# A change to a kernel

A Trainium2 kernel in raw Bass. Each change is traced through the code before it is run; then its result is given, and at the end why.

## The inputs

From the reference program:

~~~python
D_MODEL = 1024
BATCH = 1
SEQ = 256
DEPTH = 2
N_A = DEPTH // 2
N_B = DEPTH - N_A
HEAD_DIM = 64
CHUNK = 128
N_SG = 12
SG_WIDTH = N_SG * HEAD_DIM
DIL_PAIRS = ((128, 1), (512, 4), (2048, 16))
HEADS_PER_DIL = 4
N_DIL_HEADS = HEADS_PER_DIL * len(DIL_PAIRS)
DIL_Q_WIDTH = N_DIL_HEADS * HEAD_DIM
DIL_OUT_WIDTH = HEADS_PER_DIL * HEAD_DIM
N_MEM = 256
MEM_HEADS = 4
MEM_WIDTH = MEM_HEADS * HEAD_DIM
N_EXPERTS = 16
N_EXPERT_GROUPS = 4
EXPERTS_PER_GROUP = N_EXPERTS // N_EXPERT_GROUPS
TOP_K = 2
D_EXPERT = 1024
MOE_BLOCK = 128
ALPHA = (2 * DEPTH) ** 0.25
BETA = (8 * DEPTH) ** -0.25
LN_EPS = 1e-5
ATT_SCALE = 1.0 / math.sqrt(HEAD_DIM)
RET_HEADS = 8
RET_DK = 64
RET_DV = 128
RET_CHUNK = 128
RET_THETA = 10000.0
DSA_HEADS = 8
DSA_DIM = 64
ROT_DIM = DSA_DIM // 4
ROPE_THETA = 500000.0
IDX_HEADS = 4
IDX_DIM = 64
TOPK_MAX = 256
Q_BLOCK = 128
RWKV_HEADS = 8
RWKV_DIM = 64
DECAY_LORA = 64
AAA_LORA = 64
GATE_LORA = 128
RWKV_GN_EPS = 64e-5
D_FF = 2816
RMS_EPS = 1e-6
def setup_inputs(seed=0):
    out = dict(first_inputs(seed))
    for name, value in second_inputs(seed + 1).items():
        if name != "x":
            out[name + "_2"] = value
    return out
def setup_inputs(seed=0):
    import zlib
    import numpy as np
    out = dict(_drawn_inputs(seed))
    spreads = {}
    factors = {'sg_ln_g': 7.659,
     'sg_ln_b': 3.231,
     'norm_ffa_2': 2.7,
     'rwkv_w2_2': 8.0,
     'rwkv_a0_2': 2.848,
     'rwkv_k_k_2': 26.378,
     'rwkv_k_a_2': 5.21,
     'rwkv_ln_w_2': 16.819,
     'rwkv_ln_b_2': 23.986,
     'norm_ffb_2': 4.198,
     'norm_final_2': 22.842}
    for name, (base, spread) in spreads.items():
        noise = np.random.default_rng([zlib.crc32(name.encode()), seed]).standard_normal(out[name].shape)
        drawn = base * np.exp(spread * noise) if base else spread * noise
        out[name] = __import__('jax').numpy.asarray(drawn.astype(out[name].dtype))
    for name, factor in factors.items():
        out[name] = (out[name] * factor).astype(out[name].dtype)
    return out
~~~

## The kernel

This version passes the check below. Parts that the changes do not touch are left out, as marked.

~~~python
from contextlib import ExitStack
import math
import numpy as np
import concourse.bass as bass
from concourse import mybir
F32 = mybir.dt.float32
F32R = mybir.dt.float32r
I32 = mybir.dt.int32
ALU = mybir.AluOpType
ACT = mybir.ActivationFunctionType
AX = mybir.AxisListType
P = 128
D = 1024
KC = D // P
SEQ = 256
T = SEQ // P
LAYERS = 2
HD = 64
SG = 768
N_SG = SG // HD
DIL_HEADS, DIL_OUT = 12, 4
DILATIONS = (1, 4, 16)
DIL_WINDOW = 128
MEM_HEADS, MEM_W = 4, 256
EXPERTS, GROUPS = 16, 4
# ... lines 26 to 28 left out
RH, RDV = 8, 128
# ... lines 30 to 37 left out
SCALE = 1.0 / math.sqrt(HD)
# ... lines 39 to 42 left out
SLOTS = 8
RAW, HIGHS = 5, 3
EXPERT_SLOTS = 12
BANKS = 4
BLK = 256
# ... lines 48 to 59 left out
PV_STEP = P // LAYERS
# ... lines 61 to 76 left out
def constants():
# ... lines 78 to 93 left out
    two = {}
# ... lines 95 to 130 left out
class Counter:
    def __init__(self, semaphore, step=1, start=0):
        self.semaphore, self.step, self.n, self.base = semaphore, step, start, 0
    def value(self, n):
        v = n * self.step
        return v if isinstance(self.base, int) and self.base == 0 else self.base + v
    def next(self, k=1):
        self.n += k
        return self.value(self.n)
    def peek(self):
        return self.value(self.n + 1)
class Ring:
    def __init__(self, size):
        self.size, self.n, self.rounds = size, 0, 0
    def take(self):
        place, turn = self.n % self.size, self.n // self.size
        self.n += 1
        return place, turn
    def value(self, turn, step=1):
        v = turn * step
        return v if isinstance(self.rounds, int) and self.rounds == 0 else self.rounds * step + v
def build(nc, a, out, regions=("A", "moe0", "B", "moe1", "two"), layers_two=LAYERS):
    (c1_at, _), (c2_at, _) = constants()
    NC = max(max(v[1] for v in c1_at.values()), max(v[1] for v in c2_at.values()))
    with ExitStack() as ctx:
        def sb(name, shape, dt=F32):
            return ctx.enter_context(nc.sbuf_tensor(name, shape, dt))
        def sem(name):
            return ctx.enter_context(nc.semaphore(name))
# ... lines 160 to 165 left out
        X = sb("x_tok", [P, T, D])
        XT, XH = sb_twice("x_chan", [P, KC, SEQ])
# ... lines 168 to 170 left out
        ARENA = 21760
        W, W_parts = sb_twice("arena", [P, ARENA])
        ps = ctx.enter_context(nc.psum_tensor("psum", [P, 8, 512], F32))
        def view(at, *shape, of=W):
            size = int(np.prod(shape))
            assert at + size <= ARENA, (at, shape)
            v = of[:, at:at + size]
            if len(shape) == 2:
                v = v.rearrange("p (a b) -> p a b", b=shape[1])
            elif len(shape) == 3:
                v = v.rearrange("p (a b c) -> p a b c", b=shape[1], c=shape[2])
            elif len(shape) == 4:
                v = v.rearrange("p (a b c d) -> p a b c d", b=shape[1], c=shape[2], d=shape[3])
            return v
        class Layout:
            def __init__(self, at=0):
                self.at = at
            def __call__(self, *shape, of=W):
                v = view(self.at, *shape, of=of)
                self.at += int(np.prod(shape))
                return v
        def tab(at, name, *shape):
            lo, hi = at[name]
            v = C[:, lo:hi]
            if shape:
                v = v.rearrange("p (a b) -> p a b", b=shape[-1])
            return v
        ident = tab(c1_at, "ident")
        def stage_semaphores(tag, slots):
            return ([sem(f"piece_full{b}{tag}") for b in range(BANKS)],
                    [sem(f"piece_free{b}{tag}") for b in range(BANKS)],
                    [sem(f"slot_loaded{s}{tag}") for s in range(slots)],
# ... lines 203 to 209 stand in the diff
            nonlocal s_full, s_free, s_slot, s_acc_full, s_acc_free, s_used, s_v2p, s_a2p, s_v2a, s_a2v
            s_full, s_free, s_slot, s_acc_full, s_acc_free, s_used, s_v2p, s_a2p, s_v2a, s_a2v = semaphores
        s_aj = sem("sum_job_used")
        s_result = sem("result_in_x")
        s_nb = sem("passes_known")
        s_hi, s_split = sem("high_parts"), sem("weights_split")
        s_gates = sem("gates_full")
        s_half = sem("expert_rows_used")
        s_x, s_root_known = sem("tokens_ready"), sem("token_roots")
        s_exp = sem("sparse_exponentials")
        s_room = sem("arena_free_for_experts")
        s_routed = sem("channels_read_by_router")
        s_first = [sem(f"first_rows_loaded{i}") for i in range(4)]
        s_load = {n: sem(f"loaded_{n}") for n in
                  ("norms", "x", "mem", "tables1", "tables2", "ident", "sgw", "router", "brouter", "gb", "rows", "lora", "w0")}
        s_out = sem("stored")
        block = ctx.enter_context(nc.Block())
        class Engine:
            def __init__(self, eng, name):
                self.e, self.name = eng, name
                self.jobs, self.pieces = Ring(RING_OF["A"]), Ring(BANKS)
                self.next_high, self.in_high = 0, {}
                self.c = {k: Counter(s) for k, s in
                          (("acc", s_acc_full), ("accf", s_acc_free), ("v2p", s_v2p), ("a2p", s_a2p),
                           ("v2a", s_v2a), ("a2v", s_a2v), ("nb", s_nb), ("aj", s_aj),
                           ("hi", s_hi), ("split", s_split),
                           ("gates", s_gates), ("half", s_half), ("x", s_x), ("root", s_root_known), ("exp", s_exp))}
                for k, s in s_load.items():
                    self.c["l_" + k] = Counter(s, 16)
            def stage(self, name):
                use(SEMS[name])
                self.jobs, self.pieces = Ring(RING_OF[name]), Ring(BANKS)
                self.next_high, self.in_high = 0, {}
                for k in ("acc", "accf", "v2p", "a2p", "v2a", "a2v"):
# ... lines 244 to 297 left out
            def skip(self, k=1):
                self.pieces.n += k
            def take(self):
                return self.pieces.take()[0]
            def filled(self):
                return self.pieces.value((self.pieces.n - 1) // BANKS + 1)
            def emptied(self):
                return self.pieces.value((self.pieces.n - 1) // BANKS + 1)
            def read_out(self, n):
                return self.pieces.value(n // BANKS + 2)
        class Tensor(Engine):
            def pad(self):
                while self.pieces.n % BANKS:
                    b = self.take()
                    self.e.wait_ge(s_free[b], self.emptied())
# ... lines 313 to 315 left out
            def mm(self, *args, **kw):
                return nc.tensor.matmul(*args, **kw)
            def transposes(self, blocks):
                b = self.take()
                self.e.wait_ge(s_free[b], self.emptied())
                for lo, src, rows, cols in blocks:
                    last = nc.tensor.transpose(ps[0:cols, b, lo:lo + rows], src, ident[0:rows, 0:rows])
                last.then_inc(s_full[b], 1)
                return b
# ... lines 325 to 328 left out
            def gemm_tok(self, act, kc=KC, n=BLK, col=0, width=None, slot=None, first_inc=None):
                if slot is None:
                    slot = self.job()
                    self.e.wait_ge(s_slot[slot], self.landed())
                b = self.take()
                self.e.wait_ge(s_free[b], self.emptied())
                width = width or n
                w = ring[:, slot, :kc * width].rearrange("p (k n) -> p k n", n=width)
                for t in range(T):
                    for k in range(kc):
                        last = self.mm(ps[:, b, t * BLK:t * BLK + n], act[:, k, t * P:(t + 1) * P],
                                       w[:, k, col:col + n], start=(k == 0), stop=(k == kc - 1))
                        if first_inc and t == 0 and k == 0:
                            last.then_inc(first_inc, 1)
                last.then_inc(s_full[b], 1)
                return slot
            def gemm_chan(self, act, ready=None):
                slot = self.job()
                self.e.wait_ge(s_slot[slot], self.landed())
                b = self.take()
                self.e.wait_ge(s_free[b], self.emptied())
# ... lines 350 to 357 left out
        class Stream(Engine):
# ... lines 359 to 363 left out
            def wait_slot(self, held=()):
# ... lines 365 to 373 left out
            def load(self, src, n, width):
                s, r = self.jobs.take()
                self.wait_slot(() if self.before is None else (EXPERT_SLOTS - SLOTS + s,))
# ... lines 377 to 392 left out
        class Relay(Engine):
            def freed(self, jobs=1, pieces=1):
                for _ in range(pieces):
                    b, r = self.pieces.take()
                self.e.wait_ge(s_full[b], self.pieces.value(r + 1))
                self.jobs.n += jobs
                self.e.sem_inc(s_used, jobs)
            def pad(self):
# ... lines 401 to 403 left out
                if k:
                    b, r = (self.pieces.n - 1) % BANKS, (self.pieces.n - 1) // BANKS
                    self.e.wait_ge(s_full[b], self.pieces.value(r + 1))
# ... lines 407 to 411 left out
            def sync(self):
                self.e.drain()
# ... lines 414 to 423 left out
        small = sb("small", [P, 1152])
        tiny_at = [0]
        def tiny(*shape):
            size = int(np.prod(shape))
            lo = tiny_at[0]
            tiny_at[0] += size
            assert tiny_at[0] <= 1152
            r = small[:, lo:lo + size]
            if len(shape) == 2:
                r = r.rearrange("p (a b) -> p a b", b=shape[1])
            elif len(shape) == 3:
                r = r.rearrange("p (a b c) -> p a b c", b=shape[1], c=shape[2])
            return r
# ... lines 437 to 439 left out
        QM, MK0, MV0 = lay(2, SEQ), lay(2, SEQ), lay(T, MEM_W)
        PRB = lay(DIL_HEADS, T, SEQ)
        PTR = lay(2, T, SEQ)
        CAT, CAT_H = view(lay.at, KC, SEQ), lay(KC, SEQ, of=W_parts)
# ... lines 444 to 447 left out
        QT, KT, VV = lay(6, SEQ), lay(6, SEQ), lay(T, SG)
        SBUFF, BIAS = lay(2, T, SEQ), lay(2, T, SEQ)
        lay = Layout(after_mem)
        EXPERT_ROWS = [view(13568 + i * 2 * D, 2, D) for i in range(EXPERT_SLOTS - SLOTS)] + \
            [ring[:, i, :].rearrange("p (k n) -> p k n", n=D) for i in range(SLOTS)]
        FIRST_ROWS = [view(0, 2, D), view(8960, 2, D), view(11008, 2, D),
                      XT.rearrange("p c n -> p (c n)").rearrange("p (k n) -> p k n", n=D)]
        XG, PM, PG, PGT = lay(KC, P), lay(T, P), lay(T, P), lay(SEQ)
        SILU, HG, HT, YD = lay(2, 2 * BLK), lay(D), lay(KC, P), lay(D)
        LSUM, MX, NMX, RCP = (tiny(DIL_HEADS, T) for _ in range(4))
        ST, MVAR, RSTD = tiny(T, 12, 6)[:, :, 0:4, :], tiny(T, 2), tiny(T)
        EPS, LNEPS, READY = tiny(1), tiny(1), tiny(1)
        SGB = tiny(N_SG)
        NORMS = (("ln1_g", 0), ("ln1_b", 0), ("ln1_g", 1), ("ln1_b", 1), ("ln2_g", 0), ("ln2_b", 0))
        NORM_COLS = tiny(len(NORMS) * KC)
        NORM_ROWS = sb("norm_rows", [len(NORMS) * KC, P])
        TOP2, LOW2, BEST = tiny(T * GROUPS, 2), tiny(T * GROUPS, 2), tiny(T * GROUPS)
        SGBR = sb("sg_bias_rows", [N_SG, P])
        WR = sb("router_weights", [P, KC, EXPERTS])
        BR = tiny(EXPERTS)
        LG, PR, SEL, E01, GATES, POS, PSEL = (tiny(T, EXPERTS) for _ in range(7))
        GSUM, PAIR = tiny(T, 12), tiny(T, 4)
        WORK, WORK2, TOP = tiny(T, 24), tiny(T, 24), tiny(T, 8)
        CNT = tiny(8)
        POS2, GT2 = tiny(T, 2), tiny(T, 2)
        LSE, LW = tiny(DIL_HEADS, T), tiny(DIL_HEADS, T)
        LM, LS4 = tiny(DIL_OUT, T), tiny(DIL_OUT, T)
# ... lines 475 to 480 stand in the diff
            return ps[:, b, :].rearrange("p (t n) -> p t n", n=BLK)
        def rows_of(h):
            return slice((h % 2) * HD, (h % 2) * HD + HD)
        pe, v, s, g, sp = (Tensor(nc.tensor, "pe"), Lanes(nc.vector, "v"), Lanes(nc.scalar, "s"),
                           Relay(nc.gpsimd, "g"), Stream(nc.sync, "sp"))
        def norm_col(name, l):
            i = NORMS.index((name, l)) * KC
            return NORM_COLS[:, i:i + KC]
        def copy_channels(en, mine, dst, n_chunks, gain=None, bias=None):
            for i, c in enumerate(range(0, n_chunks, 2)):
# ... lines 491 to 496 left out
                for j in range(m):
                    src, o = ps[:, b, j * SEQ:(j + 1) * SEQ], dst[:, c + j, :]
                    if gain is not None:
                        if mine:
                            last = nc.vector.tensor_scalar(o, src, gain[:, c + j:c + j + 1], bias[:, c + j:c + j + 1],
                                                           ALU.mult, ALU.add)
                        else:
                            last = nc.scalar.activation(o, src, ACT.Identity, scale=gain[:, c + j:c + j + 1],
                                                        bias=bias[:, c + j:c + j + 1])
# ... lines 506 to 510 left out
        def pe_turn_tokens(src=H, ready=None):
            entry = pe.pieces.n
            banks = [pe.take() for _ in range(KC // 2)]
            for t in range(T):
                pe.e.wait_ge(ready or s_v2p, pe.c["x" if ready else "v2p"].next())
                for i, b in enumerate(banks):
                    if t == 0:
                        pe.e.wait_ge(s_free[b], pe.pieces.value((entry + i) // BANKS + 1))
# ... lines 519 to 525 left out
        def chunk_ready(entry, k):
            if k % 2 == 0:
                pe.e.wait_ge(s_free[(entry + k // 2) % BANKS], pe.read_out(entry + k // 2))
        def pe_scores(heads, q, k, first_inc=None):
            for h in heads:
                b = pe.take()
                pe.e.wait_ge(s_free[b], pe.emptied())
                for t in range(T):
                    last = pe.mm(ps[:, b, t * SEQ:(t + 1) * SEQ], q(h)[:, t * P:(t + 1) * P], k(h),
                                 start=True, stop=True)
                    if first_inc and h == heads[0] and t == 0:
                        last.then_inc(first_inc, 1)
                last.then_inc(s_full[b], 1)
        def v_scores(heads, probs, bias=None):
            for h in heads:
                b = v.take()
                v.e.wait_ge(s_full[b], v.filled())
                if bias is None:
                    nc.vector.tensor_reduce(MX[:, h, :], heads2(b), AX.X, ALU.max)
                    v.sync()
                    nc.vector.tensor_scalar(NMX[:, h, :], MX[:, h, :], -SCALE, None, ALU.mult).then_inc(s_v2a, 1)
                    continue
                more = bias(h)
                if h != heads[0] and h != heads[1]:
                    v.e.wait_ge(s_a2v, v.c["a2v"].next())
                i = heads.index(h) % 2
                nc.vector.scalar_tensor_tensor(BUF["scores"][:, i], heads2(b), SCALE, more, ALU.mult, ALU.add).then_inc(s_free[b], 1)
# ... lines 553 to 555 left out
                nc.vector.tensor_scalar(NMX[:, h, :], MX[:, h, :], -1.0, None, ALU.mult).then_inc(s_v2a, 1)
            if bias is not None:
                v.e.wait_ge(s_a2v, v.c["a2v"].next(2))
            else:
                for n in range(v.pieces.n - len(heads), v.pieces.n):
                    v.e.wait_ge(s_free[(n) % BANKS], v.read_out(n))
        def s_scores(heads, probs, bias=False):
            for h in heads:
                if bias:
                    s.skip()
                    s.e.wait_ge(s_v2a, s.c["v2a"].next())
                    i = heads.index(h) % 2
                    for t in range(T):
                        last = nc.scalar.activation(probs[:, h, t, :], BUF["scores"][:, i, t, :], ACT.Exp,
                                                    bias=NMX[:, h, t:t + 1], accum_out=LSUM[:, h, t:t + 1])
                    last.then_inc(s_a2v, 1)
                else:
                    b = s.take()
                    s.e.wait_ge(s_full[b], s.filled())
                    s.e.wait_ge(s_v2a, s.c["v2a"].next())
                    for t in range(T):
                        last = nc.scalar.activation(probs[:, h, t, :], ps[:, b, t * SEQ:(t + 1) * SEQ], ACT.Exp,
                                                    bias=NMX[:, h, t:t + 1], scale=SCALE,
                                                    accum_out=LSUM[:, h, t:t + 1])
                    last.then_inc(s_free[b], 1)
        def v_normalise(heads, probs, factor):
            v.sync()
            for h in heads:
                for t in range(T):
                    last = nc.vector.tensor_scalar(probs[:, h, t, :], probs[:, h, t, :],
                                                   factor[:, h, t:t + 1], None, ALU.mult)
                last.then_inc(s_v2p, 1)
        def pe_values(heads, probs, val, out_head, first, final, bank0=4):
            if first:
                pe.e.wait_ge(s_acc_free, pe.c["accf"].next())
# ... lines 591 to 594 left out
            def values(h, i, n):
                pe.e.wait_ge(s_free[(n) % BANKS], pe.read_out(n))
                o = out_head(h)
                at = ps[rows_of(o), bank0 + (o // 2) // 2, ((o // 2) % 2) * SEQ:((o // 2) % 2 + 1) * SEQ]
                for jt in range(T):
                    last = pe.mm(at, val(h, jt), BUF["ptr"][:, i % 2, jt, :], start=(jt == 0 and o not in done_in),
                                 stop=(jt == T - 1 and done_in.get(o, 0) == total[o] - 1))
                done_in[o] = done_in.get(o, 0) + 1
                return last
            held = None
            for i, h in enumerate(heads):
                pe.e.wait_ge(s_v2p, pe.c["v2p"].next())
# ... lines 607 to 610 left out
                held = (h, i, pe.pieces.n - 1)
            last = values(*held)
            if final:
                last.then_inc(s_acc_full, 1)
        def s_values(heads):
            for i, h in enumerate(heads):
                b = s.take()
                s.e.wait_ge(s_full[b], s.filled())
                nc.scalar.activation(BUF["ptr"][:, i % 2], heads2(b), ACT.Copy).then_inc(s_free[b], 1)
        def v_norm(buf, n, eps, gain=None, bias=None):
# ... lines 621 to 676 left out
        mem_q = lambda h: QM[rows_of(h), h // 2, :]
        def mem_k(l):
            return lambda h: MK[l][rows_of(h), h // 2, :]
        def mem_v(l):
            return lambda h, jt: MV[l][:, jt, h * HD:(h + 1) * HD]
        MH = list(range(MEM_HEADS))
        def copy_piece(en, dst):
            b = en.take()
            en.e.wait_ge(s_full[b], en.filled())
            if en is s:
                nc.scalar.activation(dst, heads2(b), ACT.Copy).then_inc(s_free[b], 1)
            else:
                nc.vector.tensor_copy(dst, heads2(b)).then_inc(s_free[b], 1)
        def v_take_acc(dst):
            v.e.wait_ge(s_acc_full, v.c["acc"].next())
            nc.vector.tensor_copy(dst, ps[:, 4, :].rearrange("p (c n) -> p c n", n=SEQ)).then_inc(s_acc_free, 1)
# ... lines 693 to 721 left out
        def pe_a():
# ... lines 723 to 728 left out
            entry = pe.pieces.n
# ... lines 730 to 734 left out
            q_piece = pe.pieces.n - 1
# ... lines 736 to 741 left out
            pe.e.wait_ge(s_free[(q_piece) % BANKS], pe.read_out(q_piece))
            pe_scores(MH, mem_q, mem_k(0))
            pe.e.wait_ge(s_v2p, pe.c["v2p"].next())
            for i in range(3):
                b = pe.take()
                pe.e.wait_ge(s_free[b], pe.emptied())
# ... lines 748 to 754 left out
            pe.e.wait_ge(s_v2p, pe.c["v2p"].next())
            pe.to_channels(UG, 6)
            for n in range(3):
                pe.e.wait_ge(s_free[(pe.pieces.n - 1 - n) % BANKS], pe.read_out(pe.pieces.n - 1 - n))
            pe.e.wait_ge(s_acc_free, pe.c["accf"].peek())
            for n in range(4):
                pe_tok((CAT_H, CAT_L), first_inc=None if n else s_room)
            pe.e.wait_ge(s_free[(pe.pieces.n - 1) % BANKS], pe.read_out(pe.pieces.n - 1))
        def s_a():
            s.e.dma_start(C[:, 0:P], a["tables1"][:, 0:P]).then_inc(s_load["ident"], 16)
            s.e.dma_start(H[:, :, :], a["mem"].rearrange("(t p) n -> p t n", p=P)).then_inc(s_load["mem"], 16)
            s.e.dma_start(X[:, :, :], a["x"].rearrange("(t p) n -> p t n", p=P)).then_inc(s_load["x"], 16)
# ... lines 767 to 775 left out
            for i in range(2 * SG // BLK):
# ... lines 777 to 779 left out
                nc.scalar.activation(UG[:, :, i * BLK:(i + 1) * BLK], heads2(b), ACT.Gelu).then_inc(s_free[b], 1)
# ... lines 781 to 797 left out
        def v_a():
# ... lines 799 to 845 left out
            v.e.wait_ge(s_acc_full, v.c["acc"].next())
# ... lines 847 to 849 left out
            nc.vector.tensor_tensor(CAT_L[:, 6:8, :], mem_out, f32(CAT_H[:, 6:8, :]), ALU.subtract).then_inc(s_acc_free, 1)
            v_low(CAT_L, CAT_H, None, 6)
            v_residual_and_stats(lambda i: i < 2 and v_part_low())
        def g_a():
            g.skip(4)
            g.freed()
            g.skip(4)
            for _ in range(1 + 7):
                g.freed()
            g.skip(4)
            g.freed()
            g.skip(4 + 3)
            g.freed()
            g.skip(4 + 3)
            for _ in range(4):
                g.freed()
        def sp_a():
# ... lines 867 to 869 left out
            sp.blocks(a["w_in_a"], 0, (RAW - 2) * BLK)
            sp.e.dma_start(C[:, P:a["tables1"].shape[1]], a["tables1"][:, P:]).then_inc(s_load["tables1"], 16)
            sp.e.dma_start(SGW[:, :, :], a["sg_w"].rearrange("g p q -> p g q")).then_inc(s_load["sgw"], 16)
            sp.e.dma_start(SGBR[:, :], a["sg_b"]).then_inc(s_load["sgw"], 16)
            sp.e.dma_start(WR[:, :, :], a["w_router"].rearrange("(k p) n -> p k n", p=P)).then_inc(s_load["router"], 16)
            sp.e.dma_start(BR[:, :], a["b_router"].partition_broadcast(P)).then_inc(s_load["brouter"], 16)
            for i, (name, l) in enumerate(NORMS):
                sp.e.dma_start(NORM_ROWS[i * KC:(i + 1) * KC, :], a[name][l:l + 1, :].rearrange("o (c p) -> (o c) p", p=P))\
                    .then_inc(s_load["norms"], 16)
            sp.blocks(a["w_in_a"], (RAW - 2) * BLK, 2 * SG + MEM_W)
# ... lines 880 to 927 stand in the diff
            v.stage("B")
# ... lines 929 to 948 stand in the diff
            v.sync()
            by = [LSE[:, d * 4:(d + 1) * 4, :] for d in range(3)]
            nc.vector.tensor_tensor(LM[:, :, :], by[0], by[1], ALU.max)
            v.sync()
            nc.vector.tensor_tensor(LM[:, :, :], LM[:, :, :], by[2], ALU.max)
            v.sync()
# ... lines 955 to 960 stand in the diff
            v.sync()
# ... lines 962 to 991 stand in the diff
            sp.stage("B")
            sp.blocks(a["w_in_b"], 0, DIL_HEADS * HD + MEM_W)
            sp.blocks(a["w_k_shared"], 0, SG)
            sp.blocks(a["w_v_shared"], 0, SG)
            for c in (0, 512):
                sp.load(a["w_out_b"][:, c:c + 512], 4, 512)
        def later_pairs(en):
            en.e.wait_ge(s_nb, en.c["nb"].next())
            more = en.e.value_load(NPASS[0:1, 0:1], min_val=0, max_val=SEQ // CAP - 1)
# ... lines 1001 to 1006 left out
        def pe_moe(l):
            pe.stage(f"moe{l}")
            entry = pe_turn_tokens(X)
# ... lines 1010 to 1012 left out
            pe.e.wait_ge(s_free[b], pe.emptied())
            for t in range(T):
                for k in range(KC):
                    if t == 0:
                        chunk_ready(entry, k)
# ... lines 1018 to 1020 left out
            pe.e.wait_ge(s_acc_free, pe.c["accf"].next())
# ... lines 1022 to 1025 left out
            pe.e.wait_ge(s_v2p, pe.c["v2p"].next())
            b = pe.take()
            pe.e.wait_ge(s_free[b], pe.emptied())
# ... lines 1029 to 1036 left out
            def two_pieces():
                opened = [pe.take() for _ in range(2)]
                for b in opened:
                    pe.e.wait_ge(s_free[b], pe.emptied())
                return opened
            def step(j, opened, act, first=None):
                rows = []
                for e in range(2):
                    if first is None:
                        slot = pe.job()
                        pe.e.wait_ge(s_slot[slot], pe.landed())
# ... lines 1048 to 1062 left out
            def gather(i):
                b = pe.take()
                pe.e.wait_ge(s_free[b], pe.emptied())
# ... lines 1066 to 1071 left out
            def read(piece):
                pe.e.wait_ge(s_free[piece % BANKS], pe.read_out(piece))
# ... lines 1074 to 1086 left out
            def down(last):
                up_piece = pe.pieces.n - 2
                pe.e.wait_ge(s_v2p, pe.c["v2p"].next())
                gathered = [] if last else [gather(0)]
                turned = []
# ... lines 1092 to 1111 left out
                if last:
                    for half in range(2):
                        read(down_piece + half)
                    for t in range(T):
                        scatter(t, 0)
                        scatter(t, 1).then_inc(s_acc_full, 1)
# ... lines 1118 to 1123 left out
            pe.e.wait_ge(s_v2p, pe.c["v2p"].next())
# ... lines 1125 to 1160 left out
        def v_moe(l):
# ... lines 1162 to 1190 left out
            of = SEL.rearrange("p t (g j) -> p (t g) j", g=GROUPS)
# ... lines 1192 to 1373 left out
        AH, AL, XL = (lay(n, SEQ, of=W_parts) for n in (D_FF // P, D_FF // P, KC))
# ... lines 1375 to 1382 left out
        RVT, RGT, QKT, STM, RO = lay(T, D), lay(T, D), lay(KC, SEQ), lay(4, 384), lay(T, D)
# ... lines 1384 to 1393 left out
        WR_, WK_, LR, WA, KKN, LWT, PI, IPI = (lay(4, SEQ), lay(4, SEQ), lay(2, SEQ), lay(4, SEQ), lay(4, SEQ),
# ... lines 1395 to 1397 left out
        VCM = lay(4, SEQ)
# ... lines 1399 to 1405 left out
        YO, SST = lay(4, SEQ), lay(4, HD)
# ... lines 1407 to 1411 left out
        lo = 8192 + (1 + 1 + 1 + 2 + 2 + 3) * 1024
        XTM = view(lo, 2 * WH, CH)
        def pv(name, n=None):
            lo = PV_AT[name]
# ... lines 1416 to 1424 left out
        def s_rate(t):
# ... lines 1426 to 1428 left out
            nc.scalar.activation(RSTD[:, t:t + 1], SS[:, t:t + 1], ACT.Sqrt, bias=EPS[:, :],
                                 scale=1.0 / D).then_inc(s_root_known, 1)
# ... lines 1431 to 1433 left out
        def f32(x):
            return x.bitcast(F32)
        def s_part_high(in_h=False):
            sl = s.job()
            buf, before = s.high(in_h)
            s.e.wait_ge(s_slot[sl], s.landed())
            if before:
                s.e.wait_ge(s_used, RAW + before)
            nc.scalar.activation(HIGH[buf], ring[:, sl, :], ACT.Copy).then_inc(s_hi, 1)
        def v_part_low(in_h=False):
            sl = v.job()
            buf, _ = v.high(in_h)
            v.e.wait_ge(s_hi, v.c["hi"].next())
            nc.vector.tensor_tensor(ring_parts[:, sl, :], ring[:, sl, :], f32(HIGH[buf]), ALU.subtract).then_inc(s_split, 1)
        def pe_parts(n, in_h=False):
            pe.e.wait_ge(s_split, pe.c["split"].next())
            sl = pe.job()
            buf, _ = pe.high(in_h)
            return [x.rearrange("p (k n) -> p k n", n=n) for x in (HIGH[buf], ring_parts[:, sl, :])]
# ... lines 1453 to 1461 left out
        def products(out, lhs, rhs, start, stop):
            pe.mm(out, lhs[0], rhs[0], start=start, stop=False)
            pe.mm(out, lhs[0], rhs[1], start=False, stop=False)
            return pe.mm(out, lhs[1], rhs[0], start=False, stop=stop)
        def pe_tok(act, entry=None, first_inc=None):
# ... lines 1467 to 1478 left out
        def pe_chan(act, entry=None):
            w = pe_parts(BLK)
            b = pe.take()
            pe.e.wait_ge(s_free[b], pe.emptied())
            for j in range(2):
                for k in range(KC):
                    if entry is not None and j == 0:
                        chunk_ready(entry, k)
                    last = products(ps[:, b, j * SEQ:(j + 1) * SEQ], [x[:, k, j * P:(j + 1) * P] for x in w],
                                    [x[:, k, :] for x in act], k == 0, k == KC - 1)
            last.then_inc(s_full[b], 1)
        def s_high(dst, gain, n_chunks=KC):
            for c in range(0, n_chunks, 2):
                b = s.take()
                s.e.wait_ge(s_full[b], s.filled())
                for j in range(2):
                    last = nc.scalar.activation(dst[:, c + j, :], ps[:, b, j * SEQ:(j + 1) * SEQ], ACT.Copy,
                                                scale=1.0 if gain is None else gain[:, c + j:c + j + 1])
                last.then_inc(s_a2v, 1)
        def v_low(dst, high, gain, n_chunks=KC):
# ... lines 1499 to 1512 left out
        def pe_ffn():
            entry = pe_turn_tokens(X, s_x)
            pe.e.wait_ge(s_acc_free, pe.c["accf"].next())
            done = [0]
# ... lines 1517 to 1567 left out
        def s_ffn(gain, ahead=None):
# ... lines 1569 to 1590 left out
        def v_ffn(gain, ahead=None):
# ... lines 1592 to 1594 left out
            for i in range(FF_STEPS):
# ... lines 1596 to 1599 left out
                banks = []
# ... lines 1601 to 1617 left out
                hi, lo = AH[:, 2 * i:2 * i + 2, :], AL[:, 2 * i:2 * i + 2, :]
# ... lines 1619 to 1657 left out
        def s_load_rows():
            at = 0
            for name, n in PV_ROWS.items():
                for l in range(LAYERS):
                    lo = l * PV_STEP + at
# ... lines 1663 to 1705 left out
        def pe_merge_sparse(n):
            pe_tok((XH, XLM))
            sparse_slot[0] = pe.gemm_tok(YTS, kc=4, col=(n % 2) * BLK, width=2 * BLK,
                                         slot=sparse_slot[0] if n % 2 else None)
# ... lines 1710 to 1932 left out
            def score(h):
                pe_scores([h], lambda h: DCT[rows_of(h), h // 2, :], dkey)
            def turned(h):
                pe.e.wait_ge(s_exp, pe.c["exp"].next())
                pe.transposes([(jt * SEQ + t * P, DPRB[:, h, t, jt * P:(jt + 1) * P], P, P)
                               for jt in range(T) for t in range(T)])
                return pe.pieces.n - 1
            def values(h, n):
                pe.e.wait_ge(s_free[n % BANKS], pe.read_out(n))
                for jt in range(T):
                    last = pe.mm(ps[rows_of(h), 4 + h // 4, (h // 2 % 2) * SEQ:(h // 2 % 2 + 1) * SEQ], DTV[:, jt, :],
                                 DPTR[:, h % 2, jt, :], start=(jt == 0), stop=(jt == T - 1))
                return last
# ... lines 1946 to 1964 left out
            def exponential(h):
                s.e.wait_ge(s_v2a, s.c["v2a"].next())
                for t in range(T):
                    last = nc.scalar.activation(DPRB[:, h, t, :], DSB[:, h % 2, t, :], ACT.Exp, bias=NMX[:, h, t:t + 1],
                                                accum_out=LSUM[:, h, t:t + 1])
                last.then_inc(s_exp, 1)
# ... lines 1971 to 2016 left out
            def softmax_head(h):
                b = v.take()
                v.e.wait_ge(s_full[b], v.filled())
                if h >= 2:
                    v.e.wait_ge(s_exp, v.c["exp"].next())
                nc.vector.scalar_tensor_tensor(DSB[:, h % 2], heads2(b), SCALE, MASK[:, :, :],
                                               ALU.mult, ALU.add).then_inc(s_free[b], 1)
                v.sync()
                nc.vector.tensor_reduce(MX[:, h, :], DSB[:, h % 2], AX.X, ALU.max)
                v.sync()
                nc.vector.tensor_scalar(NMX[:, h, :], MX[:, h, :], -1.0, None, ALU.mult).then_inc(s_v2a, 1)
# ... lines 2028 to 2719 left out
    (_, tables1), (_, tables2) = constants()
# ... lines 2721 to 2738 left out
~~~

## The check

Each version is built for the chip and then run in the instruction-level simulator with its race detector on. The run must end, and the outputs must be finite and agree with the reference within bounds. A version can fail by a data race, a semaphore race, a deadlock, NaN or inf, wrong values, a read of memory that it has not written, or a refusal by the build. The simulator fills memory that was never written with NaN and refuses most reads of bytes that still belong to an earlier tile.

## Change 1, to the kernel above

~~~diff
--- before.py
+++ after.py
@@ -203,7 +203,7 @@
                     sem("acc_full" + tag), sem("acc_free" + tag), sem("slots_used" + tag),
                     sem("vector_to_tensor" + tag), sem("scalar_to_tensor" + tag),
                     sem("vector_to_scalar" + tag), sem("scalar_to_vector" + tag))
-        RING_OF = {"A": RAW, "moe0": EXPERT_SLOTS, "B": SLOTS, "moe1": EXPERT_SLOTS, "two": RAW}
+        RING_OF = {"A": RAW, "moe0": EXPERT_SLOTS, "B": RAW, "moe1": EXPERT_SLOTS, "two": RAW}
         SEMS = {r: stage_semaphores("_" + r, slots) for r, slots in RING_OF.items()}
         s_full, s_free, s_slot, s_acc_full, s_acc_free, s_used, s_v2p, s_a2p, s_v2a, s_a2v = SEMS["A"]
         def use(semaphores):
@@ -475,6 +475,12 @@
         NPASS = sb("n_passes", [1, 1], I32)
         ones_t = tab(c1_at, "ones")
         BUF = {"scores": SBUFF, "ptr": PTR}
+        B_X_L, B_CAT_L = view(0, KC, SEQ, of=W_parts), view(11776, 4, SEQ, of=W_parts)
+        DIL_P = view(5632, 4, T, SEQ)
+        DIL_BIAS = [view(lo, T, SEQ) for lo in (2560, 3072, *range(7680, 9728, 512), *range(18432, 21504, 512))]
+        DIL_RATES = view(7680, 3, 2 * SEQ)
+        DIL_FACTOR = tiny(T, DIL_HEADS)
+        B_Y = [SBUFF[:, 0], PTR[:, 0], SBUFF[:, 1], PTR[:, 1]]
         def flat(x):
             return x.rearrange("p a b -> p (a b)")
         def heads2(b):
@@ -880,48 +886,154 @@
             sp.blocks(a["w_mem_k"][1], 0, MEM_W)
             sp.blocks(a["w_mem_v"][1], 0, MEM_W)
             sp.blocks(a["w_out_a"], 0, D)
-        DHEADS = [d * DIL_OUT + o for o in range(DIL_OUT) for d in range(3)]
-        DTHIRDS = [DHEADS[i:i + 4] for i in range(0, DIL_HEADS, 4)]
         slopes = [float(2.0 ** (-8.0 * (h + 1) / DIL_HEADS)) for h in range(DIL_HEADS)]
+        v_block_at = {2: 1, 5: 2}
         def pe_b():
             pe.stage("B")
             pe_params()
             entry = pe_turn_tokens(X)
-            pe.gemm_chan(XT, lambda k: chunk_ready(entry, k))
-            for _ in range(6):
-                pe.gemm_chan(XT)
-            for n in range(4):
+            x = (XH, B_X_L)
+            pe_chan(x, entry)
+            for _ in range(4):
+                pe_chan(x)
+            q_piece = pe.pieces.n - 2
+            pe.e.wait_ge(s_free[q_piece % BANKS], pe.read_out(q_piece))
+            pe_scores(MH, mem_q, mem_k(1))
+            for _ in range(2):
+                pe_chan(x)
+            for n in range(2):
                 pe.e.wait_ge(s_free[(pe.pieces.n - 1 - n) % BANKS], pe.read_out(pe.pieces.n - 1 - n))
-            for heads in DTHIRDS:
-                pe_scores(heads, lambda h: QT[rows_of(h), h // 2, :], lambda h: KT[rows_of(h), h // 2, :])
-                pe.gemm_tok(XT)
-            pe_values(DHEADS, PRB, lambda h, jt: VV[:, jt, h * HD:(h + 1) * HD], lambda h: h % DIL_OUT, True, True)
-            pe_scores(MH, mem_q, mem_k(1), first_inc=s_room)
-            pe_values(MH, PRB, mem_v(1), lambda h: h, True, True)
-            pe.e.wait_ge(s_acc_free, pe.c["accf"].peek())
+            def score(h):
+                pe_scores([h], lambda h: QT[rows_of(h), h // 2, :], lambda h: KT[rows_of(h), h // 2, :])
+            def turned(h):
+                pe.e.wait_ge(s_exp, pe.c["exp"].next())
+                pe.transposes([(jt * SEQ + t * P, DIL_P[:, h % 4, t, jt * P:(jt + 1) * P], P, P)
+                               for jt in range(T) for t in range(T)])
+                return pe.pieces.n - 1
+            def values(h, n):
+                pe.e.wait_ge(s_free[n % BANKS], pe.read_out(n))
+                o = h % DIL_OUT
+                for jt in range(T):
+                    last = pe.mm(ps[rows_of(o), 4 + h // DIL_OUT, o // 2 * SEQ:(o // 2 + 1) * SEQ],
+                                 VV[:, jt, h * HD:(h + 1) * HD], PTR[:, h % 2, jt, :], start=(jt == 0), stop=(jt == T - 1))
+                return last
+            for h in range(3):
+                score(h)
+            pe_tok(x)
+            pe.e.wait_ge(s_acc_free, pe.c["accf"].next())
+            v_pieces = [pe.pieces.n - 1]
+            for h in range(DIL_HEADS):
+                n = turned(h)
+                if h:
+                    if (h - 1) % DIL_OUT == 0:
+                        done = v_pieces[(h - 1) // DIL_OUT]
+                        pe.e.wait_ge(s_free[done % BANKS], pe.read_out(done))
+                    values(h - 1, held)
+                held = n
+                if h + 3 < DIL_HEADS:
+                    score(h + 3)
+                if h in v_block_at:
+                    pe_tok(x)
+                    v_pieces.append(pe.pieces.n - 1)
+            values(DIL_HEADS - 1, held).then_inc(s_acc_full, 1)
+            pe_values(MH[:2], PRB, mem_v(1), lambda h: h, False, False, 7)
+            pe.e.wait_ge(s_v2p, pe.c["v2p"].next())
+            for d in range(3):
+                b = pe.take()
+                pe.e.wait_ge(s_free[b], pe.emptied())
+                for o in range(DIL_OUT):
+                    h = d * DIL_OUT + o
+                    for t in range(T):
+                        last = pe.mm(ps[rows_of(o), b, o // 2 * SEQ + t * P:o // 2 * SEQ + (t + 1) * P],
+                                     DIL_FACTOR[:, t, h:h + 1].broadcast_to([P, HD]), ident, start=True, stop=True)
+                        if d == 0 and o == 0 and t == 0:
+                            last.then_inc(s_room, 1)
+                last.then_inc(s_full[b], 1)
+            pe_values(MH[2:], PRB, mem_v(1), lambda h: h, False, True, 7)
+            pe.e.wait_ge(s_acc_free, pe.c["accf"].value(pe.c["accf"].n + 2))
             for i in range(2):
-                slot = None
+                w = pe_parts(2 * BLK)
                 for j in range(2):
-                    slot = pe.gemm_tok(CAT, kc=4, col=j * BLK, width=2 * BLK, slot=slot)
+                    b = pe.take()
+                    pe.e.wait_ge(s_free[b], pe.emptied())
+                    for t in range(T):
+                        for k in range(4):
+                            last = products(ps[:, b, t * BLK:(t + 1) * BLK],
+                                            [z[:, k, t * P:(t + 1) * P] for z in (CAT_H, B_CAT_L)],
+                                            [z[:, k, j * BLK:(j + 1) * BLK] for z in w], k == 0, k == 3)
+                    last.then_inc(s_full[b], 1)
         def s_b():
             s.stage("B")
             s.skip()
             s_root_table()
             s_stds()
-            copy_channels(s, 0, XT, KC, norm_col("ln2_g", 0), norm_col("ln2_b", 0))
-            for dst in [QT[:, 0:2], QT[:, 2:4], QT[:, 4:6], QM, KT[:, 0:2], KT[:, 2:4], KT[:, 4:6]]:
-                copy_piece(s, dst)
+            s_part_high()
+            gain, bias = norm_col("ln2_g", 0), norm_col("ln2_b", 0)
+            for i in (1, 0, 3, 2):
+                y = B_Y[i]
+                if i % 2:
+                    s.skip(2)
+                    b, full = (s.pieces.n - 1) % BANKS, s.filled()
+                    s.e.wait_ge(s_full[b], full)
+                    for j in range(2):
+                        c = 2 * i + j
+                        nc.scalar.activation(y[:, j, :], ps[:, b, j * SEQ:(j + 1) * SEQ], ACT.Identity,
+                                             scale=gain[:, c:c + 1], bias=bias[:, c:c + 1])
+                    s.sync()
+                else:
+                    s.e.wait_ge(s_v2a, s.c["v2a"].next())
+                    nc.scalar.activation(flat(XH[:, 2 * i:2 * i + 2, :]), flat(y), ACT.Copy).then_inc(s_a2v, 1)
+                    nc.scalar.activation(flat(XH[:, 2 * i + 2:2 * i + 4, :]), flat(B_Y[i + 1]), ACT.Copy).then_inc(s_a2v, 1)
+            s_part_high()
+            s_part_high()
+            copy_piece(s, QT[:, 0:2])
+            s_part_high()
+            copy_piece(s, QT[:, 2:4])
+            s_part_high()
+            copy_piece(s, QT[:, 4:6])
             s_load_gb(a["ln1_g"][1], a["ln1_b"][1], D)
-            for i, heads in enumerate(DTHIRDS):
-                s_scores(heads, PRB, True)
-                copy_piece(s, VV[:, :, i * BLK:(i + 1) * BLK])
+            s_part_high()
+            copy_piece(s, QM)
+            s_part_high()
+            copy_piece(s, KT[:, 0:2])
+            s_scores(MH, PRB)
+            s_part_high()
+            copy_piece(s, KT[:, 2:4])
+            s_part_high()
+            copy_piece(s, KT[:, 4:6])
+            s.skip(3)
+            def exponential(h):
+                s.e.wait_ge(s_v2a, s.c["v2a"].next())
+                for t in range(T):
+                    last = nc.scalar.activation(DIL_P[:, h % 4, t, :], SBUFF[:, h % 2, t, :], ACT.Exp, bias=NMX[:, h, t:t + 1],
+                                                accum_out=LSUM[:, h, t:t + 1])
+                last.then_inc(s_exp, 1)
+            exponential(0)
+            exponential(1)
+            copy_piece(s, VV[:, :, 0:BLK])
+            for h in range(DIL_HEADS):
+                if h + 2 < DIL_HEADS:
+                    exponential(h + 2)
+                b = s.take()
+                s.e.wait_ge(s_full[b], s.filled())
+                nc.scalar.activation(PTR[:, h % 2], heads2(b), ACT.Copy).then_inc(s_free[b], 1)
+                if h + 3 < DIL_HEADS:
+                    s.skip()
+                if h in v_block_at:
+                    i = v_block_at[h]
+                    copy_piece(s, VV[:, :, i * BLK:(i + 1) * BLK])
+                if h in (0, 3, 6):
+                    s_part_high()
             s.e.wait_ge(s_v2a, s.c["v2a"].next())
             nc.scalar.activation(LSE[:, :, :], LSUM[:, :, :], ACT.Ln).then_inc(s_a2v, 1)
             s.e.wait_ge(s_v2a, s.c["v2a"].next())
             nc.scalar.activation(LW[:, :, :], LSE[:, :, :], ACT.Exp).then_inc(s_a2v, 1)
-            s_values(DHEADS)
-            s_scores(MH, PRB)
-            s_values(MH)
+            s_values(MH[:2])
+            for d in range(3):
+                b = s.take()
+                s.e.wait_ge(s_full[b], s.filled())
+                nc.scalar.activation(DIL_RATES[:, d, :], ps[:, b, :], ACT.Copy).then_inc(s_free[b], 1)
+            s_values(MH[2:])
             s_root_table()
             s.skip(4)
         def v_b():
@@ -929,20 +1041,67 @@
             v_params()
             v_add_experts(0)
             v_hats()
-            copy_channels(v, 1, XT, KC, norm_col("ln2_g", 0), norm_col("ln2_b", 0))
+            v_part_low()
+            gain, bias = norm_col("ln2_g", 0), norm_col("ln2_b", 0)
+            banks = []
+            for i in range(KC // 2):
+                banks.append(v.take())
+                if i % 2 == 0:
+                    v.e.wait_ge(s_full[banks[i]], v.filled())
+                    for j in range(2):
+                        c = 2 * i + j
+                        last = nc.vector.tensor_scalar(B_Y[i][:, j, :], ps[:, banks[i], j * SEQ:(j + 1) * SEQ],
+                                                       gain[:, c:c + 1], bias[:, c:c + 1], ALU.mult, ALU.add)
+                    last.then_inc(s_v2a, 1)
+            for i in range(KC // 2):
+                v.e.wait_ge(s_a2v, v.c["a2v"].next())
+                nc.vector.tensor_tensor(flat(B_X_L[:, 2 * i:2 * i + 2, :]), flat(B_Y[i]),
+                                        flat(f32(XH[:, 2 * i:2 * i + 2, :])), ALU.subtract).then_inc(s_free[banks[i]], 1)
+            v_part_low()
+            v_part_low()
             v_gain_and_bias(6)
             v_gb_free()
-            v.skip(7)
             dist = tab(c1_at, "reldist", SEQ)
-            def bias(h):
-                i = DHEADS.index(h) % 2
-                nc.vector.scalar_tensor_tensor(BIAS[:, i], dist, slopes[h],
-                                               tab(c1_at, f"dil{DILATIONS[h // DIL_OUT]}", SEQ), ALU.mult, ALU.add)
-                v.sync()
-                return BIAS[:, i]
-            for heads in DTHIRDS:
-                v_scores(heads, PRB, bias)
+            def biases(heads):
+                for h in heads:
+                    nc.vector.scalar_tensor_tensor(DIL_BIAS[h], dist, slopes[h],
+                                                   tab(c1_at, f"dil{DILATIONS[h // DIL_OUT]}", SEQ), ALU.mult, ALU.add)
+            v_part_low()
+            biases(range(0, 6))
+            v_part_low()
+            biases(range(6, DIL_HEADS))
+            v_part_low()
+            v.skip(5)
+            v_scores(MH, PRB)
+            nc.vector.reciprocal(RCP[:, 0:4, :], LSUM[:, 0:4, :])
+            v_normalise(MH, PRB, RCP)
+            v_part_low()
+            v_part_low()
+            v.skip(2)
+            v_part_low()
+            def softmax_head(h):
+                b = v.take()
+                v.e.wait_ge(s_full[b], v.filled())
+                if h >= 2:
+                    v.e.wait_ge(s_exp, v.c["exp"].next())
+                nc.vector.scalar_tensor_tensor(SBUFF[:, h % 2], heads2(b), SCALE, DIL_BIAS[h],
+                                               ALU.mult, ALU.add).then_inc(s_free[b], 1)
+                v.sync()
+                nc.vector.tensor_reduce(MX[:, h, :], SBUFF[:, h % 2], AX.X, ALU.max)
+                v.sync()
+                nc.vector.tensor_scalar(NMX[:, h, :], MX[:, h, :], -1.0, None, ALU.mult).then_inc(s_v2a, 1)
+            for h in range(3):
+                softmax_head(h)
+            v.skip()
+            for h in range(DIL_HEADS):
                 v.skip()
+                if h + 3 < DIL_HEADS:
+                    softmax_head(h + 3)
+                if h in v_block_at:
+                    v.skip()
+                if h in (0, 3, 6):
+                    v_part_low()
+            v.e.wait_ge(s_exp, v.c["exp"].next(2))
             nc.vector.nop().then_inc(s_v2a, 1)
             v.e.wait_ge(s_a2v, v.c["a2v"].next())
             nc.vector.tensor_tensor(LSE[:, :, :], LSE[:, :, :], MX[:, 0:12, :], ALU.add)
@@ -955,6 +1114,7 @@
             for d in range(3):
                 last = nc.vector.tensor_tensor(by[d], by[d], LM[:, :, :], ALU.subtract)
             last.then_inc(s_v2a, 1)
+            nc.vector.reciprocal(RCP[:, :, :], LSUM[:, :, :])
             v.e.wait_ge(s_a2v, v.c["a2v"].next())
             w = [LW[:, d * 4:(d + 1) * 4, :] for d in range(3)]
             nc.vector.tensor_tensor(LS4[:, :, :], w[0], w[1], ALU.add)
@@ -962,30 +1122,49 @@
             nc.vector.tensor_tensor(LS4[:, :, :], LS4[:, :, :], w[2], ALU.add)
             v.sync()
             nc.vector.reciprocal(LS4[:, :, :], LS4[:, :, :])
-            nc.vector.reciprocal(RCP[:, :, :], LSUM[:, :, :])
             v.sync()
             for d in range(3):
                 nc.vector.tensor_tensor(w[d], w[d], LS4[:, :, :], ALU.mult)
             v.sync()
-            nc.vector.tensor_tensor(RCP[:, :, :], RCP[:, :, :], LW[:, :, :], ALU.mult)
-            v_normalise(DHEADS, PRB, RCP)
-            v.skip(DIL_HEADS)
-            v_take_acc(CAT[:, 0:2, :])
-            v_scores(MH, PRB)
-            nc.vector.reciprocal(RCP[:, 0:4, :], LSUM[:, 0:4, :])
-            v_normalise(MH, PRB, RCP)
-            v.skip(4)
-            v_take_acc(CAT[:, 2:4, :])
+            nc.vector.tensor_tensor(DIL_FACTOR.rearrange("p t h -> p h t"), RCP[:, :, :], LW[:, :, :],
+                                    ALU.mult).then_inc(s_v2p, 1)
+            v.skip(2)
+            v.e.wait_ge(s_acc_full, v.c["acc"].next())
+            for d in range(3):
+                b = v.take()
+                v.e.wait_ge(s_free[b], v.read_out(v.pieces.n - 1))
+                nc.vector.tensor_tensor(DIL_RATES[:, d, :], DIL_RATES[:, d, :], ps[:, 4 + d, :], ALU.mult)
+            v.sync()
+            nc.vector.tensor_tensor(DIL_RATES[:, 0, :], DIL_RATES[:, 0, :], DIL_RATES[:, 1, :], ALU.add)
+            v.sync()
+            nc.vector.tensor_tensor(DIL_RATES[:, 0, :], DIL_RATES[:, 0, :], DIL_RATES[:, 2, :], ALU.add)
+            v.sync()
+            nc.vector.tensor_copy(flat(CAT_H[:, 0:2, :]), DIL_RATES[:, 0, :])
+            v.sync()
+            nc.vector.tensor_tensor(flat(B_CAT_L[:, 0:2, :]), DIL_RATES[:, 0, :], flat(f32(CAT_H[:, 0:2, :])),
+                                    ALU.subtract).then_inc(s_acc_free, 1)
+            v.skip(2)
+            v.e.wait_ge(s_acc_full, v.c["acc"].next())
+            nc.vector.tensor_copy(flat(CAT_H[:, 2:4, :]), ps[:, 7, :])
+            v.sync()
+            nc.vector.tensor_tensor(flat(B_CAT_L[:, 2:4, :]), ps[:, 7, :], flat(f32(CAT_H[:, 2:4, :])),
+                                    ALU.subtract).then_inc(s_acc_free, 1)
             v_residual_and_stats()
         def g_b():
             g.stage("B")
             g.skip(5)
-            for _ in range(7):
+            for _ in range(5):
                 g.freed()
-            for heads in DTHIRDS:
-                g.skip(len(heads))
+            g.skip(4)
+            for _ in range(2):
                 g.freed()
-            g.skip(DIL_HEADS + 2 * MEM_HEADS)
+            g.skip(3)
+            g.freed()
+            for h in range(DIL_HEADS):
+                g.skip(2 if h + 3 < DIL_HEADS else 1)
+                if h in v_block_at:
+                    g.freed()
+            g.skip(2 + 3 + 2)
             for _ in range(2):
                 g.freed(1, 2)
         def sp_b():
~~~

### Trace

1. Hunks in order.
 - `RING_OF["B"]` goes from SLOTS=8 to RAW=5, so stage B has five slot semaphores.
 - New views: `B_X_L` 0..2048, `B_CAT_L` 11776..12800, `DIL_P` 5632..7680, twelve `DIL_BIAS` blocks of 512, `DIL_RATES` 7680..9216, tiny `DIL_FACTOR` (24 words), and `B_Y` over `SBUFF`/`PTR`.
 - `pe_b`: split products, memory scores early, one dilated head at a time into banks 4 to 6, memory values in bank 7, a factor broadcast by matmul, and `s_room` moved there.
 - `s_b`: channel copies in halves, twelve `s_part_high`, `exponential(h)`, rates copied.
 - `v_b`: low parts, biases, early memory softmax, per-head softmax, factor with one `s_v2p`, rates times banks 4 to 6.
 - `g_b`: new skips.

2. Do the piece numbers agree? On PE, piece 0 is parameters and 1..4 the turned tokens. Five `pe_chan` take 5..9, memory scores 10..13, and two more `pe_chan` 14 and 15. `q_piece` = 10-2 = 8, the fourth channel block, which scalar copies to `QM`. Scores 0..2 take 16..18 and `pe_tok` 19. In the loop, h=0 takes 20,21; h=2 takes 24,25 and `pe_tok` 26; h=5 takes 31,32 and 33; h=8 takes 38,39; h=9..11 take 40..42. Memory values use 43,44, factors 45..47, memory values 48,49, output 50..53.
 The relay skips 5, frees 5..9, skips 10..13, frees 14,15, skips 16..18, frees 19, then 26 and 33. It skips 7 to reach 50 and frees twice by two. The counts agree.

3. Do the weight parts agree? Loads are 4+3+3+2 = 12. Scalar's `s_part_high` calls come to nine before the dilated loop and three at h in (0,3,6). Vector's `v_part_low` calls are 1+2+1+1+1+2+1+3 = 12. PE's are 7+3+2 = 12. High part 4 comes after the copy of piece 5, whose `s_full` lets the relay free job 1, so no cycle appears there. The body of `high` is left out.

4. Is the channel copy ordered? Vector writes `B_Y[0]` and `B_Y[2]`, each with `then_inc(s_v2a, 1)`. Scalar skips two to piece 2, writes `B_Y[1]`, syncs, waits for `s_v2a`, then fills `XH` chunks 0..1 and 2..3 with one `s_a2v` each. The second trip uses piece 4. Vector's subtractions wait for those four counts in order 0,1,2,3, and only then increment `s_free[banks[i]]`. The vector's own read-back of `B_Y[0]` is covered, because the `s_a2v` it waits for follows its own `s_v2a`. The Trainium skill says a same-engine read-after-write often needs such a wait, and it is present. This closes.

5. Do the arena constants collide? The base of the layout is left out. The constants are mutually consistent with `QM` at 2048: `MK0` and `MV0` at 2560 and 3072, `PRB` at 3584, heads 0..3 ending at 5632, `PTR` at 9728, `CAT_H` at 10752 with its second half at 11776, and `BIAS` at 18432. That fits but is not proved. `DIL_RATES` reuses `DIL_BIAS[2..4]`, and scalar writes it after the `s_v2a` waits that follow every softmax head, so those reads are past.

6. Is `SBUFF` reuse safe? `softmax_head(h)` for h>=2 waits for one `s_exp` each, so h=2 waits for exponential 0, and h=11 for exponential 9. `v.c["exp"].next(2)` then covers 10 and 11 before `LSUM` is used. `DIL_P[:, h % 4]` for h=4 is written after scalar copies piece 24 (`turned(2)`), which follows `turned(0)`. This closes.

7. Are the PSUM accumulators ordered? `values(11)` increments `s_acc_full`; vector waits before reading banks 4..6. Memory values go to bank 7, which no vector instruction reads until the second `s_acc_full`. PE waits for `accf` at n+2 before the output, matching the two `s_acc_free` increments.

8. The factor matmul: `DIL_FACTOR[:, t, h:h+1]` broadcast to [P,64] against `ident` gives factor[n] in every row, at the column ranges `o // 2 * SEQ + t * P`. Shapes and values fit. Who orders its read of `DIL_FACTOR` after the write? PE's only direct wait is `pe.e.wait_ge(s_v2p, pe.c["v2p"].next())`.

9. Count `s_v2p` from a base N once the token turning is done. Vector calls `v_normalise(MH, PRB, RCP)` early. Its `last.then_inc(s_v2p, 1)` stands in the head loop, giving N+1..N+4. The factor's `tensor_tensor(DIL_FACTOR..., ALU.mult).then_inc(s_v2p, 1)` gives N+5. The printed dilated loop on PE uses `s_exp` and no `s_v2p`.
 PE then runs `pe_values(MH[:2], ...)`, which takes N+1 and N+2, one per head. The factor wait takes N+3. `pe_values(MH[2:], ...)` takes N+4 and N+5. Totals match, five and five, so no wait here counts past the posts. But N+3 was posted by the normalising of memory head 2, long before the factor.

10. Does another path order the read? Before the factor matmuls PE waits for `s_free` of pieces 43 and 44 (scalar's `s_values(MH[:2])`) and of the earlier occupants of the banks of 45..47, pieces 41, 42 and 43, also freed by scalar. Scalar's last wait on vector before these copies is the second `s_v2a`, the one before `LW` exp. Vector writes the factor only after the `s_a2v` from that exp: two adds, a reciprocal, three multiplies, then `DIL_FACTOR`. Scalar does not wait for any of it. `first=False` takes no `accf` wait, and `final=False` posts nothing. `s_split` parts 11 and 12 come earlier in vector's order and are not waited on here. So no chain joins the write to the read.

11. What does this mean at run time? After exp, scalar copies two already filled banks while vector runs its chain. Either side may arrive first. The tile is fresh in `small`, so an early read would also be of unwritten words; even a late one is unordered. The Trainium skill says the engines run independently and synchronise only by semaphore. The first factor matmul also raises `s_room` without having waited for the factor.

12. Weighing: pieces, weight parts, scores, accumulators and frees close, and arena positions rest partly on unseen lines. The certain fault is the `DIL_FACTOR` read by the tensor engine against the vector write, unordered on every schedule because the wait sits at N+3 and the write posts N+5. An unwritten read depends on timing. The forecast is that the race detector reports a data race on `DIL_FACTOR`.

Verdict before the run: it fails with a data race (chance of passing: 4 in 100).

### Result

The version failed with a data race.

~~~text
RaceCondition: Single-core race (core 0)
WRITE(small) without proper synchronization with prior op READ(small) which is PE instruction #2485, but this WRITE is only synchronized with PE instructions through #2468.
Prior Instruction I-2139 :  PE Matmult wait:S[piece_free1_B]>=12 out=[dt.float32@psum_set+512:[[4096, 64], [1, 128]]] in=[dt.float32@tables_set:[[4320, 128], [1, 128]], dt.float32@small_set+813:[[1152, 128], [0, 64]]] start_tensor_calc=True stop_tensor_calc=True tile_size=(128, 64) tile_position=(0, 0)  update:S[arena_free_for_experts]++1
Current Instruction I-16159 : DVE TensorTensor out=[dt.float32@small_set+813:[[1152, 128], [1, 12], [12, 2]]] in=[dt.float32@small_set+72:[[1152, 128], [1, 24]], dt.float32@small_set+773:[[1152, 128], [1, 24]]] op=AluOpType.mult  update:S[vector_to_tensor_B]++1
~~~

## Trying a fix

Step 9 found this fault. The read through `small_set+813` is the first factor matmul, the one that raises `arena_free_for_experts`; the write is the DVE multiply into `DIL_FACTOR`. PE's wait counts to N+3, and that multiply posts N+5. The wait must count it, while memory heads 2 and 3 keep N+3 and N+4.

~~~diff
--- before.py
+++ after.py
@@ -938,5 +938,5 @@
             values(DIL_HEADS - 1, held).then_inc(s_acc_full, 1)
             pe_values(MH[:2], PRB, mem_v(1), lambda h: h, False, False, 7)
-            pe.e.wait_ge(s_v2p, pe.c["v2p"].next())
+            pe.e.wait_ge(s_v2p, pe.c["v2p"].value(pe.c["v2p"].n + 3))
             for d in range(3):
                 b = pe.take()
@@ -951,4 +951,5 @@
                 last.then_inc(s_full[b], 1)
             pe_values(MH[2:], PRB, mem_v(1), lambda h: h, False, True, 7)
+            pe.c["v2p"].next()
             pe.e.wait_ge(s_acc_free, pe.c["accf"].value(pe.c["accf"].n + 2))
             for i in range(2):
~~~

PE now waits for N+5 before the factor matmuls, and so before `s_room`. Memory heads 2 and 3 take N+3 and N+4, already reached, and the last `next()` leaves the count at N+5 without a wait. Vector needs only scalar's logarithm and exponential before posting N+5, and neither needs a factor piece, so no cycle appears. The remaining risk is a second fault in left-out lines, such as loads over the high-part buffers at the start of `moe1`. Chance of passing: 82 in 100.

The patched version passed the check.

The run confirms the cure under the simulator; the patched version was not run on a chip. It makes PE wait for the factor's own post, as the data requires, and keeps the whole change. The last `next()` only keeps the count, and no run tested it alone. The forecast's "Vector needs only scalar's logarithm and exponential" is false: vector also waits at `v.c["exp"].next(2)` for dilated heads 10 and 11. Those exponentials need no factor piece either, so its conclusion that no cycle appears stands. Its `moe1` risk was a guess at left-out lines.

## Why change 1 failed

A wait for at least a count is met by the earliest posts that reach it, whatever they stand for. The rule comes from the code's counts, with the Trainium skill's overview: engines run in parallel and only semaphores order them. Before the change vector applied the factor itself, in `v_normalise(DHEADS, PRB, RCP)`, and each head's post met its own wait in order. A chip run (not run) would be exposed to the same early read of unwritten factors, hence wrong weights.

The trace in hindsight. The forecast was right. Step 9 decided it, with the third-against-fifth count, and step 10 ruled out a second path; both recount correctly.

Step 6 is false in "is written after scalar copies piece 24 (`turned(2)`)": `exponential(4)` is issued at h=2 before that copy, so it follows piece 22 (`turned(1)`). The slot stays safe, since piece 20 (`turned(0)`) is copied earlier still.

Step 5 rested on a layout base left out, step 3 on an unseen `high`, and step 11's "already filled banks" was a timing guess. The patched version keeps those arena views and part counts, and the simulator accepted them. No second fault showed.

To carry over. When a post or a wait on a shared counting semaphore is added or moved, list the posts and the waits in each engine's order. Where one engine makes the posts in order, check that each wait's count reaches the post that it needs; the n-th wait need not be for the n-th post, as the patched wait for N+5 shows. Equal totals exclude neither a stale count nor a race.
